# A change to a kernel

A Trainium2 kernel in Tile. Each change is traced through the code before it is run; then its result is given, and at the end why.

## The inputs

From the reference program:

~~~python
D_MODEL = 2048
BATCH = 1
SEQ = 256
DEPTH = 1
DEC_BATCH = 8
DEC_SEQ = 8
PAST_LEN = 2048
PAGE_SIZE = 128
N_META = 16
EPS = 1e-6
SSD_INNER = D_MODEL
SSD_HEADDIM = 64
SSD_HEADS = SSD_INNER // SSD_HEADDIM
SSD_GROUPS = 4
SSD_STATE = 128
SSD_CONV = 4
SSD_CHUNK = 128
SSD_CONV_DIM = SSD_INNER + 2 * SSD_GROUPS * SSD_STATE
POOL_WIDTH = D_MODEL
POOL_WINDOWS = (2, 4, 8, 16)
POOL_GROUPS = 4
POOL_GROUP_WIDTH = POOL_WIDTH // POOL_GROUPS
POOL_MAX = 16
N_BRANCH = 2
OFF_Z_SSD = 0
OFF_XBC = OFF_Z_SSD + SSD_INNER
OFF_DT = OFF_XBC + SSD_CONV_DIM
OFF_Z_POOL = OFF_DT + SSD_HEADS
OFF_U_POOL = OFF_Z_POOL + POOL_WIDTH
OFF_GATES = OFF_U_POOL + POOL_WIDTH
D_IN_PROJ = OFF_GATES + N_BRANCH * D_MODEL
kernel_name = "hybrid_ssd_pool_gated_decode_step"
_first_inputs = setup_inputs
_narrow_inputs = setup_inputs
~~~

The reference program's inputs, by name, type and shape:

~~~text
x_prompt: float32 [1, 256, 2048]
x_sample: float32 [8, 8, 2048]
state_conv: float32 [1, 8, 3, 3072]
state_ssm: float32 [1, 8, 32, 64, 128]
state_pool: float32 [1, 8, 15, 2048]
meta_tokens: float32 [16, 2048]
norm_w: float32 [1, 2048]
w_in: float32 [1, 2048, 13344]
conv_w: float32 [1, 4, 3072]
conv_b: float32 [1, 3072]
dt_bias: float32 [1, 32]
a_log: float32 [1, 32]
d_skip: float32 [1, 32]
ssd_norm_w: float32 [1, 2048]
w_proj_ssd: float32 [1, 2048, 2048]
pool_mix_w: float32 [1, 4, 512, 512]
pool_mix_b: float32 [1, 4, 512]
pool_scale: float32 [1, 2048]
w_proj_pool: float32 [1, 2048, 2048]
w_out: float32 [1, 2048, 2048]
final_norm_w: float32 [2048]
~~~

## The kernel

This version passes the check below. Parts that the changes do not touch are left out, as marked.

~~~python
from contextlib import ExitStack
import concourse.bass as bass
import concourse.tile as tile
from concourse import mybir
F32 = mybir.dt.float32
F32R = mybir.dt.float32r
AF = mybir.ActivationFunctionType
ALU = mybir.AluOpType
PSUM = bass.MemoryType.PSUM
DRAM = bass.MemoryType.DRAM
D = 2048
NMETA, SEQ, NSEQ, DEC = 16, 256, 8, 8
NP_, NS = NMETA + SEQ, NSEQ * DEC
T = NP_ + NS
TV = SEQ + NS
KT = 16
G, HPG, HD, NST = 4, 8, 64, 128
NH = G * HPG
EPS = 1e-6
RAWW = 3 + NP_ + NSEQ * (3 + DEC)
ACCW = RAWW - 3
UW = NP_ + NSEQ * (15 + DEC)
HW = 1024
TOK = ((0, 128), (128, 128), (256, 80))
CBC = ((0, 16, 272), (256, 128, 272), (400, 256, 336))
# ... lines 26 to 32 stand in the diff
STK = 40
SR = 3 * STK
T2 = NP_ - NMETA
_PC = {}
_o = 0
for _n, _w in (("norm_w", 16), ("conv_w", 96), ("conv_b", 24), ("d_skip", 16), ("ssd_norm_w", 16),
               ("pool_mix_b", 16), ("pool_scale", 16), ("final_w", 16), ("dt_bias", 32), ("a_log", 32)):
    _PC[_n] = (_o, _w)
    _o += _w
NPAR = _o
def _units():
# ... lines 44 to 46 left out
    for m in range(16):
        u.append(("br", m))
        if m + 4 < 16:
            u.append(("gs", m + 4))
    us = lambda g: [("u", 4 * g + i) for i in range(4)]
    zs = lambda g: [("zp", 4 * g + i) for i in range(4)]
    u += us(0) + us(1) + zs(0) + [("mix", 0)] + us(2) + zs(1) + [("mix", 1)] + us(3) + zs(2) + [("mix", 2)]
# ... lines 54 to 57 left out
def hybrid_step(tc, ctx, io):
    nc = tc.nc
    V, S, PE, GP, SY = nc.vector, nc.scalar, nc.tensor, nc.gpsimd, nc.sync
    cp = ctx.enter_context(tc.tile_pool(name="const", bufs=1))
    wp = ctx.enter_context(tc.tile_pool(name="wp", bufs=4))
    sp = ctx.enter_context(tc.tile_pool(name="slots", bufs=1))
    tp = ctx.enter_context(tc.tile_pool(name="tp", bufs=2))
    ps = ctx.enter_context(tc.tile_pool(name="ps", bufs=2, space=PSUM))
# ... lines 66 to 69 left out
    def slot(name, shape, dt=F32):
        tag = free_slots.pop(0)
        t = pool_of(tag).tile(shape, dt, tag=tag, name=name)
        live[name] = tag
        return t
# ... lines 75 to 77 left out
    def drop(*names):
        for n in names:
            free_slots.append(live.pop(n))
    scope = ExitStack()
    cv = scope.enter_context(tc.tile_pool(name="cv", bufs=2))
    par = cp.tile([128, NPAR], F32, name="par")
    ident = cp.tile([128, 128], F32, name="ident")
    ones = cp.tile([128, 128], F32, name="ones")
    cmask = cp.tile([128, CBW], F32, name="cmask")
    umask = cp.tile([SR, 13], F32, name="umask")
    ddU = cp.tile([SR, 2, NH], F32, name="ddU")
    sconv = cv.tile([128, 24, 24], F32, name="sconv", bufs=1)
    dtt = cp.tile([128, 3, NH], F32, name="dtt")
# ... lines 91 to 96 stand in the diff
    sched = {}
    now = [0]
    def at(q, f):
        assert q >= now[0]
        sched.setdefault(q, []).append(f)
    def later(d, f):
        at(now[0] + d, f)
    def tick(q):
        now[0] = q
        for f in sched.pop(q, ()):
            f()
        now[0] = q + 1
    raws = {}
    def load_w(i, h):
        t = wp.tile([128, HW], F32, tag="raw", name=f"raw{i}_{h}")
        SY.dma_start(out=t, in_=io["wall"][i, h])
        raws[i, h] = t
    whl = {}
    def prep_hi(i, h):
        r = raws[i, h]
        hi = wp.tile([128, HW], F32R, tag="hi", name=f"hi{i}_{h}")
        S.activation(hi, r, AF.Copy)
        whl[i, h] = hi
    def prep_lo(i, h):
        r, hi = raws.pop((i, h)), whl[i, h]
        lo = wp.tile([128, HW], F32R, tag="lo", name=f"lo{i}_{h}")
        V.tensor_tensor(out=lo, in0=r, in1=hi.bitcast(F32), op=ALU.subtract)
        whl[i, h] = (hi, lo)
# ... lines 125 to 145 stand in the diff
            load_w(*halves[nload[0]])
            nload[0] += 1
# ... lines 148 to 174 stand in the diff
        PE.matmul(acc[:, :n], lhsT=hi[:, c], rhs=bh, start=first, stop=False)
# ... lines 176 to 230 stand in the diff
            PE.transpose(pt[:n, 128 * i:128 * i + 128], draw[:, t0:t0 + n], ident)
        V.memset(drawT, 0.0)
# ... lines 233 to 266 stand in the diff
        def first():
            S.activation(a[:, a0:], r[:, a0:ACCW], AF.Identity, bias=pc("conv_b", c), scale=pc("conv_w", 4 * c))
        def taps():
            for k in range(1, 4):
                V.scalar_tensor_tensor(out=a[:, a0:], in0=r[:, a0 + k:k + ACCW], scalar=pc("conv_w", 4 * c + k), in1=a[:, a0:],
                                       op0=ALU.mult, op1=ALU.add)
# ... lines 273 to 284 stand in the diff
    def dt_chain():
        pm = slot("pm", [128, 3, T])
        sm = slot("sm", [128, 3, T])
        GP.dma_start(out=pm, in_=io["pmask"])
        GP.dma_start(out=sm, in_=io["smask"])
        wk = slot("dtw", [128, 4, T])
        dT = wk[0:32, 0, :]
        dd, ddT = wk[:, 1, 0:32], wk[0:32, 1, 32:112]
        ddR = wk[0:32, 2, 0:2 * SR]
        wk2 = wk[:, 2:4, :].rearrange("p a b -> p (a b)").rearrange("p (n c h) -> p n c h", c=3, h=NH)
        x, e, z, z2, q, dA, ea = (wk2[:, n] for n in range(7))
        ea = ea[:, 0, :]
        o, w = _PC["dt_bias"]
        bias = par[:, o:o + w]
        V.tensor_tensor(out=x, in0=drawT, in1=bias.unsqueeze(1).to_broadcast([128, 3, NH]), op=ALU.add)
        V.scalar_tensor_tensor(out=e, in0=x, scalar=-1.0, in1=x, op0=ALU.mult, op1=ALU.max)
        S.activation(e, e, AF.Exp, scale=-1.0)
        V.tensor_scalar(out=z, in0=e, scalar1=2.0, scalar2=None, op0=ALU.add)
        V.reciprocal(out=z, in_=z)
        V.tensor_tensor(out=z, in0=z, in1=e, op=ALU.mult)
        V.tensor_tensor(out=z2, in0=z, in1=z, op=ALU.mult)
        V.tensor_scalar(out=q, in0=z2, scalar1=2.0 / 15, scalar2=2.0 / 13, op0=ALU.mult, op1=ALU.add)
        for k in (11, 9, 7, 5, 3, 1):
            V.tensor_tensor(out=q, in0=q, in1=z2, op=ALU.mult)
            V.tensor_scalar(out=q, in0=q, scalar1=2.0 / k, scalar2=None, op0=ALU.add)
        V.tensor_tensor(out=q, in0=q, in1=z, op=ALU.mult)
        V.scalar_tensor_tensor(out=dtt, in0=x, scalar=0.0, in1=q, op0=ALU.max, op1=ALU.add)
        o, w = _PC["a_log"]
        S.activation(ea, par[:, o:o + w], AF.Exp)
        for i in range(3):
            V.scalar_tensor_tensor(out=dA[:, i, :], in0=dtt[:, i, :], scalar=-1.0, in1=ea, op0=ALU.mult, op1=ALU.mult)
        def pe():
            pt2 = ps.tile([128, 512], F32, tag="tr", name="ps_cum", bufs=NTR)
            pq = ps.tile([128, 512], F32, tag="tr", name="ps_cumT", bufs=NTR)
            for j, (mk, need) in enumerate(((pm, ((0, 1), (1,), (1, 2))), (sm, ((0, 1, 2), (1, 2), (2,))))):
                for i, (t0, n) in enumerate(TOK):
                    for s in need[i]:
                        sn = TOK[s][1]
                        PE.matmul(pt2[:n, 96 * j + 32 * i:96 * j + 32 * i + 32], lhsT=mk[:sn, s, t0:t0 + n],
                                  rhs=dA[:sn, s, :], start=(s == need[i][0]), stop=(s == need[i][-1]))
            for s, (s0, sn) in enumerate(TOK):
                PE.matmul(pq[:32, :T], lhsT=dA[:sn, s, :], rhs=pm[:sn, s, :], start=(s == 0), stop=(s == 2))
# ... lines 327 to 335 left out
            p = ps.tile([128, 512], F32, tag="tr", name="ps_dd", bufs=NTR)
# ... lines 337 to 340 left out
            p = ps.tile([128, 512], F32, tag="tr", name="ps_ddU", bufs=NTR)
# ... lines 342 to 352 left out
    def ssd_stages_of(g):
        sd = ssd["p"]
        Bg, Cg = Bs[:, g, :], Cs[:, g, :]
        st = {}
# ... lines 357 to 367 left out
        def s_cb():
            p = ps.tile([128, 512], F32, tag="tr", name=f"ps_cb{g}", bufs=NTR)
# ... lines 370 to 378 left out
            st["xdt"] = sd.tile([128, 3, 512], F32, tag="xdt", name=f"xdt{g}", bufs=1)
            st["E"] = sd.tile([128, HPG, NS], F32, tag="E", name=f"E{g}", bufs=1)
        def s_bt():
            pb = ps.tile([128, 512], F32, tag="tr", name=f"ps_bt{g}", bufs=NTR)
# ... lines 383 to 398 left out
            pb = ps.tile([128, 512], F32, tag="tr", name=f"ps_bu{g}", bufs=NTR)
# ... lines 400 to 417 left out
        def s_tr(i):
            def f():
                t0, n = TOK[i]
                p = ps.tile([128, 512], F32, tag="tr", name=f"ps_xt{g}_{i}", bufs=NTR)
                for c in range(4):
                    PE.transpose(p[:n, 128 * c:128 * c + 128], xs[g][:, c, t0:t0 + n], ident)
                later(1, lambda: V.tensor_tensor(
                    out=v8(st["xdt"][:n, i, :]), in0=v8(p[:n, :]),
                    in1=dtt[:n, i, h0:h0 + HPG].unsqueeze(2).to_broadcast([n, HPG, HD]), op=ALU.mult))
            return f
        def s_tu(hb):
            def f():
                p = ps.tile([128, 512], F32, tag="tr", name=f"ps_xu{g}_{hb}", bufs=NTR)
                for c in range(4):
                    PE.transpose(p[:SR, 128 * c:128 * c + 128], st["rep"][:, c, hb, :], ident)
                def post():
                    t = sd.tile([128, 512], F32, tag="xu", name=f"xu{g}_{hb}", bufs=1)
                    V.tensor_tensor(out=v8(t[:SR]), in0=v8(p[:SR, :]),
                                    in1=ddU[:, hb, h0:h0 + HPG].unsqueeze(2).to_broadcast([SR, HPG, HD]), op=ALU.mult)
                    r = sd.tile([SR, 512], F32R, tag=f"xr{hb}", name=f"xr{g}_{hb}", bufs=1)
                    def turn():
                        S.activation(r, t[:SR], AF.Copy)
                        S.activation(r, r.bitcast(F32), AF.Copy, scale=umask[:, 12:13])
                    later(1, turn)
                    later(2, lambda: V.scalar_tensor_tensor(out=r, in0=t[:SR], scalar=umask[:, 11:12], in1=r.bitcast(F32),
                                                            op0=ALU.mult, op1=ALU.add))
                    st["xr", hb] = r
                later(1, post)
            return f
        def s_dec(pr):
            def f():
                m = sd.tile([128, 2, CBW], F32, tag="M", name=f"M{g}_{pr}", bufs=3)
                b = st["bc", pr // 2]
                for e in range(2):
                    hh = 2 * pr + e
                    for i, (t0, n) in enumerate(TOK):
                        o, lo, hi = CBC[i]
                        V.tensor_scalar(out=m[:n, e, o:o + hi - lo], in0=b[:n, hh % 4, lo:hi],
                                        scalar1=act_[:n, i, h0 + hh:h0 + hh + 1], scalar2=0.0,
                                        op0=ALU.subtract, op1=ALU.min)
                def exps():
                    S.activation(m[:, :, 0:CB2], m[:, :, 0:CB2], AF.Exp)
                    S.activation(m[:80, :, CB2:CBW], m[:80, :, CB2:CBW], AF.Exp)
                    if pr % 2:
                        hf = pr // 2
                        S.activation(st["E"][:, 4 * hf:4 * hf + 4, :], b[:, :, NP_:T], AF.Exp)
                    if pr == 1:
                        later(1, lambda: bc_load(1))
                def times():
                    cb = st["cb"]
                    V.tensor_tensor(out=m[:, :, 0:CB2], in0=m[:, :, 0:CB2],
                                    in1=cb[:, 0:CB2].unsqueeze(1).to_broadcast([128, 2, CB2]), op=ALU.mult)
                    V.tensor_tensor(out=m[:80, :, CB2:CBW], in0=m[:80, :, CB2:CBW],
                                    in1=cb[:80, CB2:CBW].unsqueeze(1).to_broadcast([80, 2, 80]), op=ALU.mult)
                st["M", pr] = m
                later(1, exps)
                later(2, times)
# ... lines 475 to 480 left out
            p = ps.tile([128, 512], F32, tag="st", name=f"ps_st{g}")
# ... lines 482 to 488 left out
            def f():
                p = ps.tile([128, 512], F32, tag="tr", name=f"ps_y{g}_{c}", bufs=NTR)
                m = st["M", c]
                for i, (t0, n) in enumerate(TOK):
                    o, a, b = CBC[i]
                    for e in range(2):
                        hh = 2 * c + e
                        PE.matmul(p[64 * e:64 * e + 64, a:b], lhsT=st["xdt"][:n, i, 64 * hh:64 * hh + 64],
                                  rhs=m[:n, e, o:o + b - a], start=(i == 0), stop=(i == 2), skip_group_check=True)
                y = xs[g][:, c, NMETA:T]
                later(1, lambda: V.scalar_tensor_tensor(out=y, in0=y, scalar=pc("d_skip", 4 * g + c), in1=p[:, NMETA:T],
                                                        op0=ALU.mult, op1=ALU.add))
            return f
        def s_yoff1(hb):
            def f():
                p = ps.tile([128, 512], F32, tag="st", name=f"ps_yo{g}_{hb}")
                for j in range(4):
                    b = 4 * hb + j
                    PE.matmul(p[32 * j:32 * j + 32, :], lhsT=Cg[:, NP_ + 32 * hb:NP_ + 32 * hb + 32],
                              rhs=st["hin", b // 2][:, b % 2, :], start=True, stop=True, skip_group_check=True,
                              tile_position=(0, 32 * j))
                o = sd.tile([128, 512], F32, tag="yo", name=f"yo{g}_{hb}", bufs=2)
                later(1, lambda: S.activation(o, p, AF.Copy))
                st["yo", hb] = o
            return f
        def s_yoff2(hb):
            def f():
                p = ps.tile([128, 512], F32, tag="tr", name=f"ps_yt{g}_{hb}", bufs=NTR)
                o = st["yo", hb]
                for c in range(4):
                    PE.transpose(p[:, 128 * c:128 * c + 128], o[:, 128 * c:128 * c + 128], ident)
                def post():
                    t = sd.tile([128, 4, 4, DEC], F32, tag="yof", name=f"yof{g}_{hb}", bufs=1)
                    for e in range(2):
                        r = slice(64 * e, 64 * e + 64)
                        pa = p[r, :]
                        src = bass.AP(pa.tensor, pa.offset, [pa.ap[0], [128, 4], [40, 4], [1, DEC]])
                        E = st["E"][r].rearrange("p (c e) t -> p c e t", e=2)[:, :, e, 32 * hb:32 * hb + 32]
                        V.tensor_tensor(out=t[r], in0=src, in1=E.rearrange("p c (j t) -> p c j t", j=4), op=ALU.mult)
                    y = xs[g][:, :, NP_ + 32 * hb:NP_ + 32 * hb + 32]
                    V.tensor_tensor(out=y, in0=y, in1=t.rearrange("p c j t -> p c (j t)"), op=ALU.add)
                    if hb == 1:
                        ydone.add(g)
                later(1, post)
            return f
        def s_hdec(b):
            hv = v8(st["hin", b // 2][:, b % 2, :])
            E = st["E"][:, :, DEC * b + DEC - 1:DEC * b + DEC].to_broadcast([128, HPG, HD])
            GP.tensor_tensor(out=hv, in0=hv, in1=E, op=ALU.mult)
        def s_new(b):
            def f():
                p = ps.tile([128, 512], F32, tag="st", name=f"ps_hn{g}_{b}")
                k, j = (0, 1 + b) if b < 3 else (1, b - 3)
                PE.matmul(p, lhsT=st["bm", k][:, j, :], rhs=st["xr", k], start=True, stop=True)
                h = st["hin", b // 2][:, b % 2, :]
                later(1, lambda: V.tensor_tensor(out=h, in0=h, in1=p, op=ALU.add))
            return f
        def s_store(q):
            SY.dma_start(out=io["ossms"][2 * q:2 * q + 2, :, 512 * g:512 * g + 512].rearrange("b n f -> n b f"),
                         in_=st["hin", q])
        plan = [(0, s_load), (0, s_rep), (0, s_cb), (1, s_bt), (2, s_tr(0)), (3, s_tr(1)), (4, s_tr(2)), (3, s_dec(0)),
                (5, s_dec(1)), (5, s_bu), (6, s_tu(0)), (9, s_tu(1)), (8, s_yoff1(0)), (10, s_yoff1(1)), (8, s_y(0)),
                (10, s_y(1)), (10, s_dec(2)), (12, s_dec(3)), (15, s_y(2)), (17, s_y(3)), (20, s_xde), (20, s_yoff2(0)),
                (21, s_yoff2(1)), (25, s_pstate)]
        plan += [(4 + q // 2 + q // 2, lambda q=q: hin_load(q)) for q in range(4)]
        plan += [(15 + b // 2, lambda b=b: s_hdec(b)) for b in range(8)]
        plan += [((16,17,20,21,23,24,26,27)[b], s_new(b)) for b in range(8)]
        plan += [(20 + 3 * q, lambda q=q: s_store(q)) for q in range(4)]
# ... lines 557 to 590 stand in the diff
        y = xs[g][:, :, NMETA:T]
        S.activation(h, y, AF.Copy)
        yh.append(h)
        yl.append(l)
        def low():
            V.tensor_tensor(out=l, in0=y, in1=h.bitcast(F32), op=ALU.subtract)
            drop(f"xs{g}")
        later(1, low)
    pool = {}
    def u_evac(m, acc):
        g, c = divmod(m, 4)
        u = extra["t"].tile([128, UW], F32, tag="u", name=f"u{m}")
# ... lines 603 to 610 stand in the diff
            pool["pl", g] = slot(f"pml{g}", [128, 4, TV], F32R)
        h, l = pool["ph", g][:, c, :], pool["pl", g][:, c, :]
        def means():
            s, lo = u, ULO[g]
            for lv in range(g + 1):
                n = extra["t"].tile([128, UW], F32, tag=f"ps{lv % 2}", name=f"ps{m}_{lv}", bufs=1)
                d = 1 << lv
                V.tensor_tensor(out=n[:, lo + d:UW], in0=s[:, lo + d:UW], in1=s[:, lo:UW - d], op=ALU.add)
                s, lo = n, lo + d
            pl = tp.tile([128, TV], F32, tag="t1", name=f"pl{m}")
            w = 1.0 / (2 << g)
            V.scalar_tensor_tensor(out=pl[:, 0:SEQ], in0=s[:, NMETA:NP_], scalar=w, in1=u[:, NMETA:NP_],
                                   op0=ALU.mult, op1=ALU.subtract)
            V.scalar_tensor_tensor(out=pl[:, SEQ:].rearrange("p (b j) -> p b j", b=NSEQ),
                                   in0=s[:, NP_:].rearrange("p (b j) -> p b j", b=NSEQ)[:, :, 15:], scalar=w,
                                   in1=us[:, :, 15:], op0=ALU.mult, op1=ALU.subtract)
            later(1, lambda: S.activation(h, pl, AF.Copy))
            later(2, lambda: V.tensor_tensor(out=l, in0=pl, in1=h.bitcast(F32), op=ALU.subtract))
        later(1, means)
    def zp_evac(m, acc):
# ... lines 631 to 637 stand in the diff
        if c == 0:
            ph[g] = slot(f"ph{g}", [128, 4, TV], F32R)
            pl_[g] = slot(f"pl{g}", [128, 4, TV], F32R)
        t = extra["t"].tile([128, TV], F32, tag="gs", name=f"mx{m}", bufs=5)
        S.activation(t, acc[:, 0:TV], AF.Identity, bias=pbs[:, m:m + 1], scale=pc("pool_scale", m))
        later(1, lambda: V.tensor_tensor(out=t, in0=t, in1=pool["z", g][:, c, :], op=ALU.mult))
        later(2, lambda: S.activation(ph[g][:, c, :], t, AF.Copy))
        def low():
            V.tensor_tensor(out=pl_[g][:, c, :], in0=t, in1=ph[g][:, c, :].bitcast(F32), op=ALU.subtract)
            if c == 3:
                drop(f"zp{g}", f"pmh{g}", f"pml{g}")
        later(3, low)
# ... lines 650 to 656 stand in the diff
        if c == 0:
            m1[q] = slot(f"m1{q}", [128, 4, TV])
        V.tensor_tensor(out=m1[q][:, c, :], in0=acc[:, 0:TV], in1=gates.pop(m), op=ALU.mult)
    def gp_evac(m, acc):
# ... lines 661 to 667 stand in the diff
            mh[q] = slot(f"mh{q}", [128, 4, TV], F32R)
            ml[q] = slot(f"ml{q}", [128, 4, TV], F32R)
        t = tp.tile([128, TV], F32, tag="t1", name=f"bpt{m}")
        V.tensor_tensor(out=t, in0=acc[:, 0:TV], in1=gpv[q][:, c, :], op=ALU.mult)
        V.tensor_tensor(out=t, in0=t, in1=m1[q][:, c, :], op=ALU.add)
        later(1, lambda: S.activation(mh[q][:, c, :], t, AF.Copy))
        later(2, lambda: V.tensor_tensor(out=ml[q][:, c, :], in0=t, in1=mh[q][:, c, :].bitcast(F32), op=ALU.subtract))
        if c == 3:
            drop(f"gp{q}", f"m1{q}")
    hn = {}
    fin = {}
    def wo_evac(m, acc):
        q, c = divmod(m, 4)
        y = hn[q][:, c, :]
        V.tensor_tensor(out=y, in0=y, in1=acc[:, 0:TV], op=ALU.add)
        def square():
            if m == 0:
                fin["ss"] = tp.tile([128, TV], F32, tag="ss", name="fss", bufs=1)
                S.activation(fin["ss"], y, AF.Square)
            else:
                sq = tp.tile([128, TV], F32, tag="t2", name=f"fsq{m}")
                S.activation(sq, y, AF.Square)
                fin["sq"] = sq
                if m < 15:
                    later(1, lambda: V.tensor_tensor(out=fin["ss"], in0=fin["ss"], in1=sq, op=ALU.add))
            S.activation(y, y, AF.Copy, scale=pc("final_w", m))
        if m < 15:
            later(1, square)
        else:
            square()
    VT = (0, 128, 192)
    def fin_sum(which, first):
        if first:
            fin["ps"] = ps.tile([128, 512], F32, tag="tr", name="ps_fin", bufs=NTR)
# ... lines 702 to 710 stand in the diff
        w = whl[i, qq // 2]
        n = TV
        for kk in range(4 * (qq % 2), 4 * (qq % 2) + 4):
            if kind == "mix":
                k = kk % 4
                half_k(acc[qq], w, kk, pool["ph", idx][:, k, :], pool["pl", idx][:, k, :], TV, k == 0, k == 3)
                continue
            k = 8 * (qq // 2) + kk
            if kind == "br":
                bh, bl = oper(yh, yl, k)
            elif kind == "bp":
                bh, bl = oper(ph, pl_, k)
            elif kind == "wo":
                bh, bl = oper(mh, ml, k)
# ... lines 725 to 732 stand in the diff
    V.tensor_tensor(out=pbs, in0=par[:, _PC["pool_mix_b"][0]:_PC["pool_mix_b"][0] + 16],
# ... lines 734 to 752 stand in the diff
        at(4 * NU0 + (6, 12, 16)[j], lambda j=j: dts[j]())
    first = {}
    for i, (kind, idx) in enumerate(UNITS):
        first.setdefault((kind, idx), i)
    for g in range(G):
        at(4 * first["z", 4 * g + 3] + 9, lambda g=g: norm_group(g))
    def late():
        scope.close()
        extra["p"] = ctx.enter_context(tc.tile_pool(name="slots2", bufs=1))
        free_slots.extend(f"x{j}" for j in range(10))
        extra["t"] = ctx.enter_context(tc.tile_pool(name="tp2", bufs=2))
        drop("Bs", "Cs")
# ... lines 765 to 773 stand in the diff
            for g in range(G):
                for d, f in ssd_stages_of(g):
                    at(SSD_AT + SSD_STEP * g + d, f)
        if (kind, idx) == ("gs", 0):
            late()
        if (kind, idx) == ("u", 0):
            drop(*[n for q in range(4) for n in (f"yh{q}", f"yl{q}")])
        if (kind, idx) == ("bp", 0):
            drop(*[n for q in range(4) for n in (f"xh{q}", f"xl{q}")])
        if (kind, idx) == ("wo", 0):
            drop(*[n for q in range(4) for n in (f"ph{q}", f"pl{q}")])
            for q in range(4):
                hn[q] = slot(f"hn{q}", [128, 4, TV])
                SY.dma_start(out=hn[q], in_=io["xT"][:, 4 * q:4 * q + 4, NMETA:T])
# ... lines 788 to 794 stand in the diff
                if n < len(halves):
                    prep_hi(*halves[n])
            else:
# ... lines 798 to 809 stand in the diff
                warm = tp.tile([128, 1], F32, tag="f3", name="warm", bufs=1)
                S.activation(warm, ones[:, 0:1], AF.Sqrt)
                V.tensor_copy(out=pbs[:, 0:1], in_=warm)
    wo_evac(15, acc)
    fin_sum("sq", False)
    v, t, r = (tp.tile([128, 3], F32, tag=f"f{j}", name=f"fin{j}", bufs=1) for j in range(3))
    V.tensor_scalar(out=v, in0=fin["ps"][:, 0:3], scalar1=1.0 / D, scalar2=EPS, op0=ALU.mult, op1=ALU.add)
    S.activation(t, v, AF.Sqrt)
    V.reciprocal(out=r, in_=t)
    V.tensor_tensor(out=t, in0=r, in1=r, op=ALU.mult)
    V.scalar_tensor_tensor(out=t, in0=t, scalar=-0.5, in1=v, op0=ALU.mult, op1=ALU.mult)
    V.scalar_tensor_tensor(out=r, in0=t, scalar=1.5, in1=r, op0=ALU.add, op1=ALU.mult)
    dg = tp.tile([128, 3, 128], F32, tag="dg", name="dg", bufs=1)
    p = ps.tile([128, 512], F32, tag="st", name="ps_r")
    for i, t0 in enumerate(VT):
        V.tensor_scalar(out=dg[:, i, :], in0=ident, scalar1=r[:, i:i + 1], scalar2=None, op0=ALU.mult)
        PE.matmul(p[:, t0:t0 + 128], lhsT=ones, rhs=dg[:, i, :], start=True, stop=True)
    for a, b in ((0, 1), (1, 2), (2, 4), (4, 7), (7, 8), (8, 11), (11, 12), (12, 14), (14, 16)):
        y = hn[a // 4][:, a % 4:a % 4 + b - a, :]
        V.tensor_tensor(out=y, in0=y, in1=p[:, :TV].unsqueeze(1).to_broadcast([128, b - a, TV]), op=ALU.mult)
        SY.dma_start(out=io["oy"][:, a:b, :], in_=y)
def _masks():
    import numpy as np
    s = np.arange(T)
    seg = np.where(s < NP_, -1, (s - NP_) // DEC)
    same = seg[:, None] == seg[None, :]
    a, t = s[:, None], s[None, :]
    mid = NP_ // 2
# ... lines 838 to 842 left out
    def rows(m):
        o = np.zeros((128, 3, T), np.float32)
        for i, (t0, n) in enumerate(TOK):
            o[:n, i] = m[t0:t0 + n]
        return o
    cm = np.zeros((128, CBW), np.float32)
    for i, (t0, n) in enumerate(TOK):
        o, lo, hi = CBC[i]
        cm[:n, o:o + hi - lo] = causal[t0:t0 + n, lo:hi]
# ... lines 852 to 862 left out
def kernel(**inputs):
# ... lines 864 to 869 left out
    xT = np.ascontiguousarray(x.T.reshape(KT, 128, T).transpose(1, 0, 2))
# ... lines 871 to 891 left out
    par = np.concatenate([pieces[k] for k in _PC], 1)
    sconv = a["state_conv"][0].reshape(NSEQ, 3, 24, 128).transpose(3, 2, 0, 1).reshape(128, 24, 24)
# ... lines 894 to 896 left out
    wdt = w_in[:, 5120:5152].reshape(KT, 128, NH).transpose(1, 0, 2)
# ... lines 898 to 904 left out
    io = {k: nc.dram_tensor(k, v.shape, F32, kind="ExternalInput").ap() for k, v in ins.items()}
    io.update({k: nc.dram_tensor(k, v, F32, kind="ExternalOutput").ap() for k, v in outs.items()})
# ... lines 907 to 923 left out
~~~

## The check

Each version is built for the chip and then run in the instruction-level simulator with its race detector on. The run must end, and the outputs must be finite and agree with the reference within bounds. A version can fail by a data race, a semaphore race, a deadlock, NaN or inf, wrong values, a read of memory that it has not written, or a refusal by the build. The simulator fills memory that was never written with NaN and refuses most reads of bytes that still belong to an earlier tile. Tile gives a tile its slot at its first write; tiles of one tag take their slots in the order in which the code first writes them, while other ready work may be reordered; a deadlock over slots is found when the kernel is built. The race detector takes semaphore waits and drains, with what follows from them, as order. Queue order serves between TensorE's matmuls and transposes, except in the row-tile case below; on another engine it does not order a compute instruction's write after an earlier compute instruction's read, whatever the distance. It also counts as data races, when nothing orders them, two engines on one PSUM bank and 32-partition quadrant, reads included; two matmuls from different row tiles of one tiling mode into one bank and quadrant; and two Pool instructions in which different Q7 cores both read or both write the same 16 partitions, the cores being counted from each operand's start partition. A wait on an engine's compute instruction covers its earlier compute instructions. Most reads of SBUF or PSUM bytes last written under another tensor's name are refused, padding included.

## Change 1, to the kernel above

~~~diff
--- before.py
+++ after.py
@@ -26,7 +26,7 @@
 CBW = 480
 CB2 = 400
 NU0 = 8
-NACC, NTR, NWARM = 3, 3, 10
+NACC, NTR, NWARM = 3, 3, 16
 SSD_AT, SSD_STEP = 52, 24
 ULO = (14, 12, 8, 0)
 CLO = 12
@@ -91,6 +91,7 @@
     act_ = cp.tile([128, 3, NH], F32, name="acum")
     dend = cp.tile([128, 3, NH], F32, name="dend")
     pbs = cp.tile([128, 16], F32, name="pbs")
+    rstd = cp.tile([128, T], F32, name="rstd_x")
     def pc(name, i):
         o, _ = _PC[name]
         return par[:, o + i:o + i + 1]
@@ -125,21 +126,33 @@
     def prep(i, h):
         prep_hi(i, h)
         prep_lo(i, h)
-    def rsqrt(out, ss, n, name):
-        v = tp.tile([128, n], F32, tag="nv", name=f"nv{name}", bufs=1)
-        t = tp.tile([128, n], F32, tag="nt", name=f"nt{name}", bufs=1)
+    def spread_rstd(ss, n, scale, name, done):
+        at_ = (0, 128, n - 128)
+        p = ps.tile([128, 512], F32, tag="st", name=f"ps_sum{name}")
+        for i, t0 in enumerate(at_):
+            PE.matmul(p[:, i:i + 1], lhsT=ss[:, t0:t0 + 128], rhs=ones[:, 0:1], start=True, stop=True, skip_group_check=True)
+        v, t, r = (tp.tile([128, 3], F32, tag=f"f{j}", name=f"sr{name}{j}", bufs=1) for j in range(3))
+        dg = tp.tile([128, 3, 128], F32, tag="dg", name=f"dg{name}", bufs=1)
         def f1():
-            V.tensor_scalar(out=v, in0=ss, scalar1=n_scale[name[0]], scalar2=EPS, op0=ALU.mult, op1=ALU.add)
+            V.tensor_scalar(out=v, in0=p[:, 0:3], scalar1=scale, scalar2=EPS, op0=ALU.mult, op1=ALU.add)
             S.activation(t, v, AF.Sqrt)
         def f2():
-            V.reciprocal(out=out, in_=t)
-            V.tensor_tensor(out=t, in0=out, in1=out, op=ALU.mult)
+            V.reciprocal(out=r, in_=t)
+            V.tensor_tensor(out=t, in0=r, in1=r, op=ALU.mult)
             V.scalar_tensor_tensor(out=t, in0=t, scalar=-0.5, in1=v, op0=ALU.mult, op1=ALU.mult)
-            V.scalar_tensor_tensor(out=out, in0=t, scalar=1.5, in1=out, op0=ALU.add, op1=ALU.mult)
-        return f1, f2
-    n_scale = {"i": 1.0 / D, "g": 1.0 / 512, "f": 1.0 / D}
+            V.scalar_tensor_tensor(out=r, in0=t, scalar=1.5, in1=r, op0=ALU.add, op1=ALU.mult)
+            for i in range(3):
+                V.tensor_scalar(out=dg[:, i, :], in0=ident, scalar1=r[:, i:i + 1], scalar2=None, op0=ALU.mult)
+        def f3():
+            q = ps.tile([128, 512], F32, tag="st", name=f"ps_rs{name}")
+            for i, t0 in enumerate(at_):
+                PE.matmul(q[:, t0:t0 + 128], lhsT=ones, rhs=dg[:, i, :], start=True, stop=True, skip_group_check=True)
+            later(1, lambda: done(q))
+        later(1, f1)
+        later(2, f2)
+        later(3, f3)
     NU = len(UNITS)
-    halves = [(i, h) for i in range(NU) for h in range(2)]
+    halves = [(0, 0), (1, 0), (0, 1), (1, 1)] + [(i, h) for i in range(2, NU) for h in range(2)]
     nload = [0]
     def load_to(n):
         while nload[0] < min(n, len(halves)):
@@ -148,27 +161,31 @@
     start = ExitStack()
     s0 = start.enter_context(tc.tile_pool(name="start", bufs=1))
     wdt = s0.tile([128, KT, NH], F32, name="wdt")
-    xg = [slot(f"x{q}", [128, 4, T]) for q in range(4)]
-    sq = [slot(f"sq{q}", [128, 4, T]) for q in range(4)]
-    wh = [s0.tile([128, 4, T], F32R, name=f"wh{q}") for q in range(4)]
-    wl = [s0.tile([128, 4, T], F32R, name=f"wl{q}") for q in range(4)]
+    xg = [s0.tile([128, 4, T], F32, name=f"x{q}") for q in range(4)]
+    sq = [s0.tile([128, 4, T], F32, name=f"sq{q}") for q in range(4)]
+    wh = [slot(f"xh{q}", [128, 4, T], F32R) for q in range(4)]
+    wl = [slot(f"xl{q}", [128, 4, T], F32R) for q in range(4)]
     SY.dma_start(out=par, in_=io["par"])
     load_to(1)
     SY.dma_start(out=xg[0][:, 0:2, :], in_=io["xT"][:, 0:2, :])
     SY.dma_start(out=xg[0][:, 2:4, :], in_=io["xT"][:, 2:4, :])
+    load_to(2)
+    SY.dma_start(out=xg[1], in_=io["xT"][:, 4:8, :])
     SY.dma_start(out=wdt, in_=io["wdt"])
-    SY.dma_start(out=xg[1], in_=io["xT"][:, 4:8, :])
-    load_to(2)
-    for q in range(2, 4):
-        SY.dma_start(out=xg[q], in_=io["xT"][:, 4 * q:4 * q + 4, :])
+    load_to(3)
+    SY.dma_start(out=xg[2], in_=io["xT"][:, 8:12, :])
     load_to(4)
+    SY.dma_start(out=xg[3], in_=io["xT"][:, 12:16, :])
+    SY.dma_start(out=ident, in_=io["ident"])
+    SY.dma_start(out=sconv, in_=io["sconv"])
+    load_to(5)
+    SY.dma_start(out=umask, in_=io["umask"])
+    SY.dma_start(out=cmask, in_=io["cmask"])
+    load_to(7)
     V.memset(ones, 1.0)
     warm = ps.tile([128, 512], F32, tag="st", name="ps_warm")
     for j in range(NWARM):
         PE.matmul(warm[:, 0:128], lhsT=ones, rhs=ones, start=(j == 0), stop=(j == NWARM - 1))
-    V.tensor_copy(out=pbs, in_=warm[:, 0:16])
-    o = _PC["norm_w"][0]
-    GP.tensor_tensor(out=wdt, in0=wdt, in1=par[:, o:o + 16].unsqueeze(2).to_broadcast([128, KT, NH]), op=ALU.mult)
     def half_k(acc, w, kk, bh, bl, n, first, last):
         hi, lo = w
         c = slice(128 * kk, 128 * kk + 128)
@@ -176,55 +193,69 @@
         PE.matmul(acc[:, :n], lhsT=hi[:, c], rhs=bl, start=False, stop=False)
         PE.matmul(acc[:, :n], lhsT=lo[:, c], rhs=bh, start=False, stop=last)
     psd = ps.tile([128, 512], F32, tag="tr", name="ps_dt0", bufs=NTR)
-    acc0 = ps.tile([128, 512], F32, tag="acc", name="acc0", bufs=NACC)
-    prep(0, 0)
-    for q in range(4):
-        if q == 2:
-            prep(0, 1)
+    acc2 = [ps.tile([128, 512], F32, tag="acc", name=f"acc{j}", bufs=NACC) for j in range(2)]
+    o = _PC["norm_w"][0]
+    def split_hi(q):
         for c in range(4):
             k = 4 * q + c
             if c:
                 S.activation(wh[q][:, c, :], xg[q][:, c, :], AF.Copy, scale=pc("norm_w", k))
             else:
                 V.tensor_scalar(out=wh[q][:, c, :], in0=xg[q][:, c, :], scalar1=pc("norm_w", k), scalar2=None, op0=ALU.mult)
+    def split_lo(q):
         for c in range(4):
-            k = 4 * q + c
-            V.scalar_tensor_tensor(out=wl[q][:, c, :], in0=xg[q][:, c, :], scalar=pc("norm_w", k),
+            V.scalar_tensor_tensor(out=wl[q][:, c, :], in0=xg[q][:, c, :], scalar=pc("norm_w", 4 * q + c),
                                    in1=wh[q][:, c, :].bitcast(F32), op0=ALU.mult, op1=ALU.subtract)
-        if q < 2:
-            GP.tensor_tensor(out=sq[q], in0=xg[q], in1=xg[q], op=ALU.mult)
+    for q in range(4):
+        h = q // 2
+        if q == 0:
+            prep_hi(0, 0)
+            split_hi(0)
+            prep_hi(1, 0)
+            split_lo(0)
+            prep_lo(0, 0)
+            V.tensor_copy(out=pbs, in_=warm[:, 0:16])
+            prep_lo(1, 0)
+            V.tensor_tensor(out=wdt, in0=wdt, in1=par[:, o:o + 16].unsqueeze(2).to_broadcast([128, KT, NH]), op=ALU.mult)
         else:
-            S.activation(sq[q], xg[q], AF.Square)
-        for k in range(4 * q, 4 * q + 4):
-            half_k(acc0, whl[0, q // 2], k % 8, wh[q][:, k % 4, :], wl[q][:, k % 4, :], T, k == 0, k == 15)
+            split_hi(q)
+            if q < 3:
+                prep_hi(q - 1, 1)
+            split_lo(q)
+            if q < 3:
+                prep_lo(q - 1, 1)
+        for part in range(3):
+            for u in range(2):
+                w = whl[u, h]
+                for c in range(4):
+                    k = 4 * q + c
+                    cc = slice(128 * (k % 8), 128 * (k % 8) + 128)
+                    PE.matmul(acc2[u][:, :T], lhsT=w[part // 2][:, cc], rhs=(wl if part == 1 else wh)[q][:, c, :],
+                              start=(k == 0 and part == 0), stop=(k == 15 and part == 2))
         for c in range(4):
-            k = 4 * q + c
-            PE.matmul(psd[32 * c:32 * c + 32, :T], lhsT=wdt[:, k, :], rhs=xg[q][:, c, :], start=(q == 0), stop=(q == 3),
-                      skip_group_check=True, tile_position=(0, 32 * c))
-        if q == 1:
-            GP.tensor_tensor(out=sq[0], in0=sq[0], in1=sq[1], op=ALU.add)
-        if q > 0:
-            r = sq[q if q > 1 else 0]
-            GP.tensor_tensor(out=r[:, 0:2, :], in0=r[:, 0:2, :], in1=r[:, 2:4, :], op=ALU.add)
-            GP.tensor_tensor(out=r[:, 0, :], in0=r[:, 0, :], in1=r[:, 1, :], op=ALU.add)
-    GP.dma_start(out=sconv, in_=io["sconv"])
-    GP.dma_start(out=ident, in_=io["ident"])
-    GP.dma_start(out=cmask, in_=io["cmask"])
-    GP.dma_start(out=umask, in_=io["umask"])
-    rstd = tp.tile([128, T], F32, tag="rstd", name="rstd", bufs=1)
+            PE.matmul(psd[32 * c:32 * c + 32, :T], lhsT=wdt[:, 4 * q + c, :], rhs=xg[q][:, c, :], start=(q == 0),
+                      stop=(q == 3), skip_group_check=True, tile_position=(0, 32 * c))
+    for u in range(2):
+        for h in range(2):
+            whl.pop((u, h))
+    prep_hi(2, 0)
+    for q in range(4):
+        S.activation(sq[q], xg[q], AF.Square)
+    prep_hi(2, 1)
+    prep_lo(2, 0)
+    for d, e in ((0, 1), (2, 3), (0, 2)):
+        V.tensor_tensor(out=sq[d], in0=sq[d], in1=sq[e], op=ALU.add)
+    ss = sq[0]
+    V.tensor_tensor(out=ss[:, 0:2, :], in0=ss[:, 0:2, :], in1=ss[:, 2:4, :], op=ALU.add)
+    V.tensor_tensor(out=ss[:, 0, :], in0=ss[:, 0, :], in1=ss[:, 1, :], op=ALU.add)
+    prep_lo(2, 1)
     draw = s0.tile([128, T], F32, name="draw")
     drawT = cp.tile([128, 3, NH], F32, name="drawT")
     def rstd_make():
-        pst = ps.tile([128, 512], F32, tag="st", name="ps_rms")
-        for q in (0, 2, 3):
-            PE.matmul(pst[:, :T], lhsT=ones, rhs=sq[q][:, 0, :], start=(q == 0), stop=(q == 3))
-        for f in rsqrt(rstd, pst[:, :T], T, "i"):
-            f()
-        V.tensor_tensor(out=draw, in0=psd[:, :T], in1=rstd, op=ALU.mult)
-        drop("sq0", "sq1", "sq2", "sq3")
-        for q in range(4):
-            xh.append(slot(f"xh{q}", [128, 4, T], F32R))
-            xl.append(slot(f"xl{q}", [128, 4, T], F32R))
+        def done(p):
+            S.activation(rstd, p[:, :T], AF.Copy)
+            V.tensor_tensor(out=draw, in0=psd[:, :T], in1=rstd, op=ALU.mult)
+        spread_rstd(ss[:, 0, :], T, 1.0 / D, "x", done)
     def draw_turn():
         pt = ps.tile([128, 512], F32, tag="tr", name="ps_dt", bufs=NTR)
         for i, (t0, n) in enumerate(TOK):
@@ -233,34 +264,19 @@
         for i, (t0, n) in enumerate(TOK):
             V.tensor_reduce(out=drawT[:n, i, :], in_=pt[:n, 128 * i:128 * i + 128].rearrange("p (c h) -> p h c", c=4),
                             axis=mybir.AxisListType.X, op=ALU.add)
-    xh, xl = [], []
-    def xnorm(k):
-        q, c = divmod(k, 4)
-        x = xg[q][:, c, :]
-        V.scalar_tensor_tensor(out=x, in0=x, scalar=pc("norm_w", k), in1=rstd, op0=ALU.mult, op1=ALU.mult)
-        def low():
-            GP.tensor_tensor(out=xl[q][:, c, :], in0=x, in1=xh[q][:, c, :].bitcast(F32), op=ALU.subtract)
-            if c == 3:
-                drop(f"x{q}")
-        later(1, lambda: S.activation(xh[q][:, c, :], x, AF.Copy))
-        later(2, low)
     Bs = slot("Bs", [128, G, T])
     Cs = slot("Cs", [128, G, T])
     xs = {}
     prompt = lambda a: a[:, 0:NP_]
-    def conv(c, acc, dst, raw=False, lo=0):
+    def conv(c, acc, dst, lo=0):
         r = cv.tile([128, RAWW], F32, tag="rawf", name=f"rawf{c}")
         rs = r[:, 3 + NP_:].rearrange("p (b j) -> p b j", b=NSEQ)
         if not lo:
             GP.memset(r[:, 0:3], 0.0)
-        GP.tensor_copy(out=rs[:, :, 0:3], in_=sconv[:, c, :].rearrange("p (b j) -> p b j", b=NSEQ))
+        S.activation(rs[:, :, 0:3], sconv[:, c, :].rearrange("p (b j) -> p b j", b=NSEQ), AF.Copy)
         v = lambda t, e: t[:, NP_ - e:T - e].rearrange("p (b j) -> p b j", b=NSEQ)
-        if raw:
-            V.tensor_tensor(out=r[:, 3 + lo:3 + NP_], in0=acc[:, 0:NP_ - lo], in1=rstd[:, lo:NP_], op=ALU.mult)
-            V.tensor_tensor(out=rs[:, :, 3:], in0=v(acc, lo), in1=v(rstd, 0), op=ALU.mult)
-        else:
-            S.activation(r[:, 3 + lo:3 + NP_], acc[:, 0:NP_ - lo], AF.Copy)
-            S.activation(rs[:, :, 3:], v(acc, lo), AF.Copy)
+        V.tensor_tensor(out=r[:, 3 + lo:3 + NP_], in0=acc[:, 0:NP_ - lo], in1=rstd[:, lo:NP_], op=ALU.mult)
+        V.tensor_tensor(out=rs[:, :, 3:], in0=v(acc, lo), in1=v(rstd, 0), op=ALU.mult)
         later(1, lambda: SY.dma_start(out=io["oconv"][c], in_=r[:, NP_:RAWW]))
         a = cv.tile([128, ACCW], F32, tag="cacc", name=f"cacc{c}")
         a0 = lo + 3 if lo else 0
@@ -273,12 +289,9 @@
         def silu():
             S.activation(dst[:, a0:NP_], a[:, a0:NP_], AF.Silu)
             S.activation(dst[:, NP_:T].rearrange("p (b j) -> p b j", b=NSEQ), samp(a), AF.Silu)
-        if raw:
-            later(1, first)
-        else:
-            first()
-        later(2 if raw else 1, taps)
-        later(3 if raw else 2, silu)
+        later(1, first)
+        later(2, taps)
+        later(3, silu)
     def samp(a):
         return bass.AP(a.tensor, a.offset + NP_ + 3, [a.ap[0], [11, NSEQ], [1, DEC]])
     acT = dr.tile([NH, T], F32, name="acT")
@@ -557,34 +570,32 @@
         return sorted(plan, key=lambda p: p[0])
     gn = {}
     yh, yl = [], []
+    def times_rstd(t, acc):
+        V.tensor_tensor(out=t, in0=acc[:, 0:TV], in1=rstd[:, NMETA:T], op=ALU.mult)
     def z_evac(m, acc):
         g, c = divmod(m, 4)
         assert g in ydone
         sz = tp.tile([128, TV], F32, tag="t1", name=f"sz{m}")
-        S.activation(sz, acc[:, 0:TV], AF.Silu)
+        times_rstd(sz, acc)
         y = xs[g][:, c, NMETA:T]
-        later(1, lambda: V.tensor_tensor(out=y, in0=y, in1=sz, op=ALU.mult))
+        later(1, lambda: S.activation(sz, sz, AF.Silu))
+        later(2, lambda: V.tensor_tensor(out=y, in0=y, in1=sz, op=ALU.mult))
         if c == 0:
             gn[g] = tp.tile([128, TV], F32, tag="ss", name=f"ss{g}", bufs=1)
-            later(2, lambda: S.activation(gn[g], y, AF.Square))
+            later(3, lambda: S.activation(gn[g], y, AF.Square))
         else:
             def square():
                 sq = tp.tile([128, TV], F32, tag="t2", name=f"sqy{m}")
                 S.activation(sq, y, AF.Square)
                 later(1, lambda: GP.tensor_tensor(out=gn[g], in0=gn[g], in1=sq, op=ALU.add))
-            later(2, square)
+            later(3, square)
     def norm_group(g):
-        p = ps.tile([128, 512], F32, tag="st", name=f"ps_gn{g}")
-        PE.matmul(p[:, :TV], lhsT=ones, rhs=gn[g], start=True, stop=True)
-        def scale():
+        def scale(r):
             for c in range(4):
                 y = xs[g][:, c, NMETA:T]
-                V.scalar_tensor_tensor(out=y, in0=y, scalar=pc("ssd_norm_w", 4 * g + c), in1=r, op0=ALU.mult, op1=ALU.mult)
-        r = tp.tile([128, TV], F32, tag="rstd", name=f"rg{g}", bufs=1)
-        f1, f2 = rsqrt(r, p[:, :TV], TV, f"g{g}")
-        later(1, f1)
-        later(2, f2)
-        later(4, scale)
+                V.scalar_tensor_tensor(out=y, in0=y, scalar=pc("ssd_norm_w", 4 * g + c), in1=r[:, :TV], op0=ALU.mult,
+                                       op1=ALU.mult)
+        spread_rstd(gn[g], TV, 1.0 / 512, f"g{g}", scale)
     def y_split(g):
         h = slot(f"yh{g}", [128, 4, TV], F32R)
         l = slot(f"yl{g}", [128, 4, TV], F32R)
@@ -603,8 +614,9 @@
         us = u[:, NP_:].rearrange("p (b j) -> p b j", b=NSEQ)
         SY.dma_start(out=us[:, :, 0:15], in_=io["spool"][m].rearrange("p (b j) -> p b j", b=NSEQ))
         lo = ULO[g]
-        S.activation(u[:, lo:NP_], acc[:, 0:NP_ - lo], AF.Copy)
-        S.activation(us[:, :, 15:], acc[:, NP_ - lo:T - lo].rearrange("p (b j) -> p b j", b=NSEQ), AF.Copy)
+        V.tensor_tensor(out=u[:, lo:NP_], in0=acc[:, 0:NP_ - lo], in1=rstd[:, lo:NP_], op=ALU.mult)
+        V.tensor_tensor(out=us[:, :, 15:], in0=acc[:, NP_ - lo:T - lo].rearrange("p (b j) -> p b j", b=NSEQ),
+                        in1=rstd[:, NP_:T].rearrange("p (b j) -> p b j", b=NSEQ), op=ALU.mult)
         later(1, lambda: SY.dma_start(out=io["opool"][m], in_=u[:, 256:UW]))
         if c == 0:
             pool["ph", g] = slot(f"pmh{g}", [128, 4, TV], F32R)
@@ -631,7 +643,9 @@
         g, c = divmod(m, 4)
         if c == 0:
             pool["z", g] = slot(f"zp{g}", [128, 4, TV])
-        S.activation(pool["z", g][:, c, :], acc[:, 0:TV], AF.Silu)
+        t = pool["z", g][:, c, :]
+        times_rstd(t, acc)
+        later(1, lambda: S.activation(t, t, AF.Silu))
     ph, pl_ = {}, {}
     def mix_evac(g, c, acc):
         m = 4 * g + c
@@ -650,7 +664,8 @@
     gates, m1, mh, ml, gpv = {}, {}, {}, {}, {}
     def gs_evac(m, acc):
         t = extra["t"].tile([128, TV], F32, tag="gs", name=f"gs{m}", bufs=5)
-        S.activation(t, acc[:, 0:TV], AF.Sigmoid)
+        times_rstd(t, acc)
+        later(1, lambda: S.activation(t, t, AF.Sigmoid))
         gates[m] = t
     def br_evac(m, acc):
         q, c = divmod(m, 4)
@@ -661,7 +676,9 @@
         q, c = divmod(m, 4)
         if c == 0:
             gpv[q] = slot(f"gp{q}", [128, 4, TV])
-        S.activation(gpv[q][:, c, :], acc[:, 0:TV], AF.Sigmoid)
+        t = gpv[q][:, c, :]
+        times_rstd(t, acc)
+        later(1, lambda: S.activation(t, t, AF.Sigmoid))
     def bp_evac(m, acc):
         q, c = divmod(m, 4)
         if c == 0:
@@ -702,9 +719,6 @@
         for i, t0 in enumerate(VT):
             PE.matmul(fin["ps"][:, i:i + 1], lhsT=fin[which][:, t0:t0 + 128], rhs=ones[:, 0:1], start=first and i == 0,
                       stop=not first, skip_group_check=True)
-    def xoper(k, full):
-        a = slice(0, T) if full else slice(NMETA, T)
-        return xh[k // 4][:, k % 4, a], xl[k // 4][:, k % 4, a]
     def oper(hs, ls, k):
         return hs[k // 4][:, k % 4, :], ls[k // 4][:, k % 4, :]
     def quarter_mm(i, qq, acc, kind, idx):
@@ -725,8 +739,7 @@
             else:
                 lo = {"B": 0, "C": CLO, "xs": 0, "u": ULO[idx // 4]}.get(kind, NMETA)
                 n = T - lo
-                a, b = (wh, wl) if i < NU0 else (xh, xl)
-                bh, bl = a[k // 4][:, k % 4, lo:T], b[k // 4][:, k % 4, lo:T]
+                bh, bl = wh[k // 4][:, k % 4, lo:T], wl[k // 4][:, k % 4, lo:T]
             half_k(acc, w, kk, bh, bl, n, k == 0, k == 15)
         if qq % 2:
             whl.pop((i, qq // 2))
@@ -734,19 +747,18 @@
                     in1=par[:, _PC["pool_scale"][0]:_PC["pool_scale"][0] + 16], op=ALU.mult)
     def evac(i, kind, idx, acc):
         if kind == "B":
-            conv(16 + idx, acc, Bs[:, idx, :], i < NU0)
+            conv(16 + idx, acc, Bs[:, idx, :])
         elif kind == "C":
-            conv(20 + idx, acc, Cs[:, idx, :], i < NU0, CLO)
+            conv(20 + idx, acc, Cs[:, idx, :], CLO)
         elif kind == "xs":
             if idx % 4 == 0:
                 xs[idx // 4] = slot(f"xs{idx // 4}", [128, 4, T])
             conv(idx, acc, xs[idx // 4][:, idx % 4, :])
         else:
             dict(z=z_evac, gs=gs_evac, br=br_evac, u=u_evac, zp=zp_evac, gp=gp_evac, bp=bp_evac, wo=wo_evac)[kind](idx, acc)
-    at(7, rstd_make)
-    at(11, draw_turn)
-    for k in range(KT):
-        at(8 + 5 * k // 4, lambda k=k: xnorm(k))
+    now[0] = 8
+    at(9, rstd_make)
+    at(14, draw_turn)
     dts = []
     at(4 * NU0 + 1, lambda: dts.extend(dt_chain()))
     for j in range(3):
@@ -765,9 +777,12 @@
         SY.dma_start(out=io["opold"], in_=io["spold"])
         for g in range(4):
             at(4 * first["gs", 0] + 10 + g, lambda g=g: y_split(g))
-    prep(*halves[2])
-    load_to(7)
+    prep(*halves[6])
+    load_to(11)
     for i, (kind, idx) in enumerate(UNITS):
+        if i < 2:
+            at(12 + 2 * i, lambda i=i, k=kind, j=idx: evac(i, k, j, acc2[i]))
+            continue
         if i == NU0:
             start.close()
             ssd["p"] = scope.enter_context(tc.tile_pool(name="ssd", bufs=1))
@@ -788,7 +803,7 @@
         if kind == "mix":
             acc = [ps.tile([128, 512], F32, tag="tr" if c < 3 else "acc", name=f"acc{i}_{c}", bufs=3) for c in range(4)]
         else:
-            acc = acc0 if i == 0 else ps.tile([128, 512], F32, tag="acc", name=f"acc{i}", bufs=NACC)
+            acc = ps.tile([128, 512], F32, tag="tr" if i == 3 else "acc", name=f"acc{i}", bufs=NACC)
         for qq in range(4):
             if qq % 2 == 0:
                 n = 2 * i + qq // 2 + 3
@@ -798,12 +813,11 @@
                 if n < len(halves):
                     prep_lo(*halves[n])
                 load_to(n + 5)
-            if i:
-                quarter_mm(i, qq, acc, kind, idx)
+            quarter_mm(i, qq, acc, kind, idx)
             if kind == "mix":
                 at(4 * i + qq + 1, lambda g=idx, c=qq, a=acc: mix_evac(g, c, a[c]))
             elif qq == 3 and (kind, idx) != ("wo", 15):
-                at(max(4 * i + 4, 8 + i), lambda i=i, k=kind, j=idx, a=acc: evac(i, k, j, a))
+                at(max(4 * i + 4, 12 + 2 * i), lambda i=i, k=kind, j=idx, a=acc: evac(i, k, j, a))
             tick(4 * i + qq)
             if (kind, idx, qq) == ("wo", 15, 2):
                 fin_sum("ss", True)
~~~

### Trace

1. The diff in order.
- NWARM goes from 10 to 16.
- `rstd` becomes a const tile [128, T].
- `rsqrt` becomes `spread_rstd`, using PSUM tag "st", small tiles f0 to f2, and "dg".
- `halves` is reordered for units 0 and 1.
- x and sq move to the start pool; wh and wl take named slots xh*/xl*.
- Loads are re-sequenced on SY.
- Units 0 and 1 are computed together into `acc2` (two "acc" banks), with the dt product in `psd` ("tr").
- The sum of squares moves to ScalarE and VectorE; `rstd_make` becomes staged.
- `xnorm` is removed, so conv, z, u, zp, gs and gp evacuations multiply by `rstd`.
- The clock starts at 8, with `rstd_make` at 9, `draw_turn` at 14, and evacuations at `12 + 2 * i` for units 0 and 1.
- Unit 3 takes a "tr" bank.

2. Do the weight halves match their loads? `halves` begins (0,0), (1,0), (0,1), (1,1), (2,0), (2,1), (3,0). The start block prepares (0,0) and (1,0) at q=0, (0,1) at q=1 and (1,1) at q=2, then (2,0) and (2,1); `prep(*halves[6])` takes (3,0). In the loop, i=2, qq=0 gives n = 4+0+3 = 7, which is (3,1). `load_to(7)`, `load_to(11)` and the loop's `load_to(n + 5)` keep every half loaded before its prep. The four pops remove the halves of units 0 and 1. The indices agree.

3. Can the raw ring of four block SY for ever? The fifth raw load needs raw0_0 back, which `prep_hi(0, 0)` and `prep_lo(0, 0)` release. They need only half (0,0), and the PE products need xg and wdt. par, the first four halves, all four xg and wdt are issued on SY before `load_to(5)`. The later loads wait on preps whose inputs are ahead of them. The hi and lo rings also hold four: the fifth, for (2,0), waits for the products of unit 0's first half, which are already traced. No cycle shows.

4. Are the PSUM banks within the limit? Tags are st 2, tr 3 and acc 3, eight banks of 2 KiB. `acc2` holds two acc banks and unit 2 takes the third. Unit 3 takes a tr bank beside `psd`. Unit 4's first matmul is traced during trip 16, after the evacuation reads for units 0 and 1 at 12 and 14. Each output of these units is at most 336 fp32 columns, inside one bank.

5. Are the accumulation flags sound? For each u, `start` is true only at k=0, part=0, and `stop` only at k=15, part=2. Each u has its own bank, so one start does not clear the other's bits. `psd` starts at q=0 for four 32-partition column tiles. The Trainium skill's PSUM page puts the clear per bank and quadrant, so these four groups are independent. In `spread_rstd` three single-column starts hit one bank, but each is a complete group of one matmul. A later start clears bits and leaves data, so the earlier columns stay.

6. Are the new operands legal? The removed GpSimd copies and multiplies are replaced by ScalarE and VectorE work, and no GpSimd instruction reads PSUM. `p[:, 0:3]` is the single PSUM input of its VectorE op. In conv, acc is PSUM and `rstd` is SBUF, again one PSUM input. In `scale`, y is SBUF and r is PSUM. These are allowed.

7. Who writes `rstd` before its first read? The only writer is `S.activation(rstd, p[:, :T], AF.Copy)` inside `done`. The chain starts at `at(9, rstd_make)`. `tick(q)` sets `now[0] = q` before running its functions, so at 9:
- `later(1, f1)` gives 10;
- `later(2, f2)` gives 11;
- `later(3, f3)` gives 12.

Inside `f3`, at 12, `later(1, lambda: done(q))` gives 13. So `rstd` is written at tick 13, and `draw` with it; `draw_turn` at 14 follows correctly.

8. When is `rstd` first read? For i=0 the loop runs `at(12 + 2 * i, ...)`, which is 12; for i=1 it is 14. Unit 2 ticks 8, 9, 10, 11, and unit 3's first quarter ticks 12. At tick 12 the list holds the unit 0 evacuation, appended before tick 8, and then `f3`, appended at tick 9. The evacuation runs first. The lines that open UNITS are left out, but the old raw flag, `i < NU0`, reached only the B and C calls, and `conv` for xs had none, so the first eight units are B and C. Both call `conv`, whose immediate line is `V.tensor_tensor(out=r[:, 3 + lo:3 + NP_], in0=acc[:, 0:NP_ - lo], in1=rstd[:, lo:NP_], op=ALU.mult)`. The next line reads `v(rstd, 0)`. Neither is deferred with `later`; only `first`, `taps` and `silu` are.

9. Can the scheduler put the write first? The dependency follows traced order: the read comes before the tile's first write, so there is no write for it to wait on, and the later write is ordered after the read instead. `rstd` is a fresh tile in `const` under the name "rstd_x", and no memset or DMA fills it. The old code wrote `rstd` wholly inside tick 7 and evacuated from tick 8, which held the order; the four-stage chain has removed that margin. Unit 1, at 14, is after the write. Only unit 0 meets the empty tile.

10. Remaining places. In z, square at +3 and add at +4 after an evacuation at 4i+4 end at 4i+8, before `norm_group` at +9. gs writes its gate and applies Sigmoid one tick later; the UNITS lead that separates it from br is four units. ident is loaded on SY and read in `f2` after its DMA is traced. The space total cannot be formed from the printed lines; the slot moves swap equal sizes and `rstd` adds 1344 bytes against removed scratch.

11. Weighing: loads, banks, flags and operands close. The read of `rstd` at tick 12, one tick before its only write at 13, is certain on every schedule. The forecast is a refused read of memory never written, met at unit 0's evacuation, before the NaN it would yield could reach an output.

Verdict before the run: it reads memory that it has not written, or goes out of bounds (chance of passing: 4 in 100).

### Result

The version read memory that it had not written, or went out of bounds.

~~~text
RuntimeError: Attempt to read data for sbuf tensor rstd_x_88 (id: 17) accessed memory that's uninitialized
~~~

## Trying a fix

Steps 7 to 9 found this fault. The message's `rstd_x_88` is the tile named "rstd_x", read by unit 0's `conv` at tick 12, before `done` fills it at 13. Evacuations must follow tick 13; starting at 14, still two ticks apart, also preserves the two-buffer `rawf` and `cacc` spacing.

~~~diff
--- before.py
+++ after.py
@@ -782,5 +782,5 @@
     for i, (kind, idx) in enumerate(UNITS):
         if i < 2:
-            at(12 + 2 * i, lambda i=i, k=kind, j=idx: evac(i, k, j, acc2[i]))
+            at(14 + 2 * i, lambda i=i, k=kind, j=idx: evac(i, k, j, acc2[i]))
             continue
         if i == NU0:
@@ -818,5 +818,5 @@
                 at(4 * i + qq + 1, lambda g=idx, c=qq, a=acc: mix_evac(g, c, a[c]))
             elif qq == 3 and (kind, idx) != ("wo", 15):
-                at(max(4 * i + 4, 12 + 2 * i), lambda i=i, k=kind, j=idx, a=acc: evac(i, k, j, a))
+                at(max(4 * i + 4, 14 + 2 * i), lambda i=i, k=kind, j=idx, a=acc: evac(i, k, j, a))
             tick(4 * i + qq)
             if (kind, idx, qq) == ("wo", 15, 2):
~~~

The first six evacuations come at 14, 16, 18, 20, 22 and 24, all after the write at 13. Accumulators 0 and 1 are read by 14 and 16, before units 4 and 5 write their banks in trips 16 and 20. No tile or byte is added. The remaining risk is a later fault that the early stop hid, in code the run had not reached; the printed gate, pool and norm stages show none. Chance of passing: 84 in 100.

The patched version passed the check.

The run confirms that `rstd` now has its writer before unit 0 reads it; the patched version was not run on a chip. The patch cures the fault. It gives up two ticks in the evacuations of units 0 to 4, whose banks stay held longer in traced order. By the printed ticks units 1 to 4 already came after 13, so the fault itself asks only that unit 0 move. "Evacuations must follow tick 13" holds only while `at(9, rstd_make)` stays. The second hunk, which keeps the spacing for units 2 to 4, was not tested alone.

## Why change 1 failed

The deciding rule is the check's own: a VectorE read of SBUF bytes that nothing has written is refused. Tile orders a read only after writes traced before it, so a read traced ahead of a tile's first write has no producer to wait for. Before the change, the whole of the `rsqrt` that fills `rstd` was traced in one tick and the first evacuation came in the next. A chip would be harmed too, by the code: unit 0 would be scaled by whatever SBUF held, and its `oconv` rows would be wrong (not run).

The trace in hindsight. Steps 7 and 8 decided it, and step 9 closed the doubt whether the scheduler could put the write first. Two side statements are wrong, and neither touches the forecast. Step 8 says that in `conv` only `first`, `taps` and `silu` are deferred, but the `oconv` store is too, by `later(1, lambda: SY.dma_start(...))`. Step 10 gives the lead of gs over br as four units: the printed loop sets gs four indices ahead, which is four to seven entries of UNITS for the gates that it appends.

Step 8's reading that the first units are B and C rests on left-out UNITS lines, inferred from the old `i < NU0` flag; the read through `conv` would be the same for xs. Step 10's gate lead also leans partly on those lines, and its space total was left open. The failure itself does not test the later z and gs points; the patched version bears them out for the check only. The message is a refused read in the simulator, which runs after the build, so the build had already found room for the tiles.

To carry over. When a value computed within one scheduled callback is turned into a chain of `later` stages, add up the chain to the tick of the final write and compare it with the tick of the earliest reader, above all where the destination is a new tile with no other writer.
